# A change to a kernel

A Trainium2 kernel in raw Bass. Each change is traced through the code before it is run; then its result is given, and at the end why.

## The inputs

From the reference program:

~~~python
D_MODEL = 1024
BATCH = 1
SEQ = 256
DEPTH = 2
N_MIXERS = 2
N_A_LAYERS = (DEPTH + 1) // 2
N_B_LAYERS = DEPTH // 2
N_HEADS = 16
HEAD_DIM = 64
N_KV_HEADS = 4
GROUP = N_HEADS // N_KV_HEADS
IDX_HEADS = 8
IDX_DIM = 64
TOPK_MAX = 256
Q_BLOCK = 128
Q_W = N_HEADS * HEAD_DIM
KV_W = N_KV_HEADS * HEAD_DIM
IQ_W = IDX_HEADS * IDX_DIM
DSA_WIDTHS = (Q_W, KV_W, KV_W, IQ_W, IDX_DIM, IDX_HEADS)
DSA_IN = sum(DSA_WIDTHS)
DSA_SPLITS = tuple(int(s) for s in np.cumsum(DSA_WIDTHS)[:-1])
RWKV_HEAD = 64
RWKV_HEADS = D_MODEL // RWKV_HEAD
DECAY_LORA = 64
AAA_LORA = 64
GATE_LORA = 160
GN_EPS = 64e-5
D_FF = 2816
N_MOD = 9
RMS_EPS = 1e-6
kernel_name = "hybrid_dsa_rwkv7_macaron_adaln"
~~~

The reference program's inputs, by name, type and shape:

~~~text
x: float32 [1, 256, 1024]
c: float32 [1, 1024]
ada_w: float32 [2, 1024, 9216]
ada_b: float32 [2, 9216]
ffn_w_gu: float32 [2, 2, 1024, 5632]
ffn_w_down: float32 [2, 2, 2816, 1024]
dsa_w_in: float32 [1, 1024, 2120]
dsa_q_norm: float32 [1, 64]
dsa_k_norm: float32 [1, 64]
dsa_ik_norm: float32 [1, 64]
dsa_w_out: float32 [1, 1024, 1024]
rwkv_mu: float32 [1, 6, 1024]
rwkv_w_rkv: float32 [1, 3, 1024, 1024]
rwkv_w0: float32 [1, 1024]
rwkv_w1: float32 [1, 1024, 64]
rwkv_w2: float32 [1, 64, 1024]
rwkv_a0: float32 [1, 1024]
rwkv_a1: float32 [1, 1024, 64]
rwkv_a2: float32 [1, 64, 1024]
rwkv_g1: float32 [1, 1024, 160]
rwkv_g2: float32 [1, 160, 1024]
rwkv_k_k: float32 [1, 1024]
rwkv_k_a: float32 [1, 1024]
rwkv_r_k: float32 [1, 16, 64]
rwkv_ln_w: float32 [1, 1024]
rwkv_ln_b: float32 [1, 1024]
rwkv_w_out: float32 [1, 1024, 1024]
~~~

## The kernel

This version passes the check below. Parts that the changes do not touch are left out, as marked.

~~~python
from contextlib import ExitStack
import concourse.bass as bass
from concourse import mybir
P = 128
F32 = mybir.dt.float32
F32R = mybir.dt.float32r
BF16 = mybir.dt.bfloat16
ALU = mybir.AluOpType
ACT = mybir.ActivationFunctionType
AX = mybir.AxisListType
RMS_EPS = 1e-6
def trunk(nc, a, out):
    SEQ, D = a["x"].shape[1:]
# ... lines 14 to 24 left out
    CH = 32
    NC = SEQ // CH
# ... lines 27 to 44 left out
    ADA_DONE = tuple(sum(n for _, n in ADA_FFN[:f]) for f in range(4))
    ADA_DSA = 14
    ctx = ExitStack()
    with ctx:
# ... lines 49 to 75 left out
        ident = place("ident", [P, P])
# ... lines 77 to 85 left out
        chunk_decay = place("chunk_decay", [P, KD, NC])
# ... lines 87 to 171 left out
        kv = place("kv", [P, NC - 1, HALF], at=xT_at)
# ... lines 173 to 178 left out
        S = place("S", [P, KD, HD], at=r0 + 16 * K1)
# ... lines 180 to 188 left out
        bank = [ctx.enter_context(nc.psum_tensor(f"bank{i}", [P, HALF], F32)) for i in range(8)]
# ... lines 190 to 201 left out
        front_in = [[sem(f"front_in_{j}_{i}") for i in range(FRONT_PIECES[j])] for j in range(ADA_FRONT)]
# ... lines 203 to 282 left out
        wt_ready = sem("wt_ready")
        wt_out = sem("wt_out")
# ... lines 285 to 357 left out
        def _(sp):
# ... lines 359 to 403 left out
            def dsa():
# ... lines 405 to 408 left out
                for i, (c0, width, _) in enumerate(DSA_IN):
# ... lines 410 to 517 left out
        def _(pool):
            nc.gpsimd.memset(front_bias[:], 0.0).then_inc(consts, 1)
            nc.gpsimd.memset(stat[:, 8:9], RMS_EPS).then_inc(consts, 1)
            nc.gpsimd.memset(ident[:], 0.0).then_inc(consts, 1)
# ... lines 522 to 524 left out
            nc.gpsimd.affine_select(out=ident[:], in_=ident[:], compare_op=ALU.not_equal, fill=1.0, base=0,
# ... lines 526 to 557 left out
        def _(pe):
# ... lines 559 to 577 left out
            def turn_x(q, parts=range(4)):
                for i in parts:
                    pe.wait_ge(xn_ready, 4 * q + i + 1)
                    for k in range(4):
                        mm = nc.tensor.transpose(bank[4 + i][:, k * P:(k + 1) * P], xn[:, i % 2, k * P:(k + 1) * P],
                                                 ident[:])
# ... lines 584 to 588 left out
            def turn_tile(q, t):
                for d in range(2):
                    pe.wait_ge(xn_ready, 4 * q + 2 * t + d + 1)
                    for k in range(4):
                        mm = nc.tensor.transpose(bank[2 * t + d][:, k * P:(k + 1) * P], xn[:, d, k * P:(k + 1) * P], ident[:])
# ... lines 594 to 631 left out
            def turn_hidden(ub, half, first=False):
# ... lines 633 to 635 left out
                for t in range(2):
                    mm = nc.tensor.transpose(TB[half][:, t * P:(t + 1) * P], hid[:, half, t * P:(t + 1) * P], ident[:])
# ... lines 638 to 710 left out
            def dsa(q):
                for i, (_, width, _) in enumerate(DSA_IN):
# ... lines 713 to 723 left out
                def turn_group(g):
# ... lines 725 to 742 left out
                    for j, tile in enumerate(tiles):
                        mm = nc.tensor.transpose(bank[b][:, j * P:(j + 1) * P], tile, ident[:])
# ... lines 745 to 757 left out
                for i in range(2 * QH + 6):
# ... lines 759 to 767 left out
                    if 0 <= j < 2 * QH:
# ... lines 769 to 772 left out
                        for s in range(t + 1):
                            mm = nc.tensor.transpose(bank[4 + hh % 2][:, (t + s) * P:(t + s + 1) * P],
                                                     probs[:, j % 4, s * P:(s + 1) * P], ident[:])
# ... lines 776 to 791 left out
            def rwkv(q):
# ... lines 793 to 827 left out
                def turn_k(d):
# ... lines 829 to 831 left out
                    for dst, src in zip(into, (kk_toks[d], k_toks[d])):
                        for t in range(TT):
                            for j in range(4):
                                mm = nc.tensor.transpose(dst[t][:, j * P:(j + 1) * P], src[:, t, j * P:(j + 1) * P], ident[:])
                            mm.then_inc(turned, 1)
                def ba(d):
                    into = (bank[0], bank[1]) if d == 0 else TB
                    pe.wait_ge(ab_ready, d + 1)
                    for j in range(4):
                        for n in range(NC):
                            for e in range(2):
# ... lines 843 to 847 left out
                                if j == 3 and n == NC - 1:
                                    mm.then_inc(ba_ready, 1)
                def ak():
                    pe.wait_ge(ba_out, 2)
                    pe.wait_ge(kd_ready, 2)
                    for j in range(KD):
                        for n in range(NC):
                            for e in range(2):
# ... lines 856 to 860 left out
                                if j == KD - 1 and n == NC - 1:
# ... lines 862 to 878 left out
                def turn_r(d):
                    into = G if d == 0 else bank[2:4]
                    pe.wait_ge(proj_out, 10 + 2 * d)
                    for t in range(TT):
                        for j in range(4):
                            mm = nc.tensor.transpose(into[t][:, j * P:(j + 1) * P], r_tok[:, t, j * P:(j + 1) * P], ident[:])
# ... lines 885 to 929 left out
                for i in range(12):
                    what, t, d = i // 4, i // 2 % 2, i % 2
                    if i >= 4:
                        pe.wait_ge(tok_out, i - 3)
                    else:
                        pe.wait_ge(x1_out, i + 1)
                    for j in range(4):
                        mm = nc.tensor.transpose(ring[i % 4][:, j * P:(j + 1) * P],
                                                 srcs[what][:, 4 * d + j, t * P:(t + 1) * P], ident[:])
                    mm.then_inc(turned, 1)
                def pairs(t, into):
                    for j in range(KD):
                        for cc in range(4):
                            for i, sta in enumerate((bT, kdT)):
                                for e in range(2):
                                    part = (half_of(e), j, chunk_of(4 * t + cc))
                                    mm = nc.tensor.matmul(into[e][chunk_of(cc), (2 * j + i) * CH:(2 * j + i + 1) * CH],
                                                          sta[part], rT[part], start=True, stop=True,
                                                          tile_position=(e * HD, cc * CH))
                                    if j == KD - 1 and cc == 3 and i:
                                        mm.then_inc(pairs_mm, 1)
                pe.wait_ge(r_ready, 2)
                pairs(0, G)
                pairs(1, bank[2:4])
                pe.wait_ge(lora1_in, 5 * 16)
                for t in range(TT):
                    ts = slice(t * P, (t + 1) * P)
                    for d in range(2):
                        ds = slice(d * HALF, (d + 1) * HALF)
                        pe.wait_ge(tok_out, 9 + 2 * t + d)
                        nc.tensor.matmul(ring[2 * t + d][:], hid_g[:, 0, ts], g2[:, 0, ds], start=True, stop=False)
                        mm = nc.tensor.matmul(ring[2 * t + d][:], hid_g[0:GL - P, 1, ts], g2[0:GL - P, 1, ds],
                                              start=False, stop=True)
                        mm.then_inc(g_ready_rwkv, 1)
                def state_update(c, sta, values, out_bank):
                    t, cc = divmod(c, 4)
                    rows = chunk_of(cc)
                    for hh in range(RH):
                        e, j = hh % 2, hh // 2
                        mm = nc.tensor.matmul(out_bank[e * HD:(e + 1) * HD, j * HD:(j + 1) * HD],
                                              sta[rows, t, hs(hh)], values[rows, t, hs(hh)],
                                              start=j == 0, stop=j == KD - 1, skip_group_check=True,
                                              tile_position=(cc * CH, e * HD))
                    return mm
                for c in range(NC - 1):
                    if c < 4:
                        pe.wait_ge(g_out, c + 1)
                    else:
                        pe.wait_ge(kv_out, c - 3)
                    state_update(c, kd_tok, v_tok, ring[c % 4]).then_inc(kv_mm, 1)
                def outputs(t, what, values, into, chunks=range(4), first=False):
                    for _, _, mm in by_chunk(t, lambda rows, hh: rp[t][rows, hh, what, :],
                                             lambda rows, hh: values[rows, t, hs(hh)], into, chunks, first):
                        pass
                    return mm
                ys = [G, bank[0:2]]
                u0s = [bank[0:2], TB]
                pe.wait_ge(pairs_out, 4)
                outputs(0, 1, v_tok, ys[0], first=True)
                pe.wait_ge(pairs_out, 6)
                pe.wait_ge(rk_ready, 1)
                for t in range(TT):
                    for k in range(KD):
                        mm = nc.tensor.matmul(bank[2][:, t * RH + 2 * k:t * RH + 2 * k + 2],
                                              rk[:, k, t * P:(t + 1) * P], rk_heads[:, k, :], start=True, stop=True)
                mm.then_inc(bonus_ready, 1)
                def u0(t):
                    pe.wait_ge(inv_back[t], 4 * 16)
                    for j, e, mm in by_chunk(t, lambda rows, hh: inv[rows, t, hh, :], lambda rows, hh: U[rows, t, hs(hh)], u0s[t]):
                        if t == 0 and j == KD - 1:
                            mm.then_inc(u_mm, 1)
                def wt(t, cc, into):
                    rows = chunk_of(cc)
                    for hh in range(RH):
                        e, j = hh % 2, hh // 2
                        mm = nc.tensor.matmul(into[half_of(e), j * CH:(j + 1) * CH], a_tok[rows, t, hs(hh)], inv[rows, t, hh, :],
                                              start=True, stop=True, tile_position=(cc * CH, e * HD))
                    mm.then_inc(wt_ready, 1)
                pe.wait_ge(kv_out, NC - 1)
                u0(0)
# ... lines 1010 to 1015 stand in the diff
                    if c:
                        pe.wait_ge(s_ready, c)
                        for j in range(KD):
                            for e in range(2):
                                mm = nc.tensor.matmul(u0s[t][e][rows, j * HD:(j + 1) * HD], WT[half_of(e), j, ts],
                                                      S[half_of(e), j, :], start=False, stop=True, skip_group_check=True,
                                                      tile_position=(e * HD, cc * CH))
                                if j == KD - 1:
                                    mm.then_inc(u_mm, 1)
                        for j in range(KD):
                            for e in range(2):
# ... lines 1027 to 1032 stand in the diff
                    if c < NC - 1:
                        state_update(c, b_tok, U, bank[2]).then_inc(s_mm, 1)
                    mm = outputs(t, 0, U, ys[t], [cc])
                    if t == 1:
# ... lines 1037 to 1042 stand in the diff
                    if c < 4:
                        pe.wait_ge(wt_out, 2 if c == 0 else c + 4)
                        wt(1, c, bank[3])
                def turn_y(t, into):
                    for d in range(2):
                        pe.wait_ge(m_ready[t], d + 1)
                        for k in range(4):
                            mm = nc.tensor.transpose(into[d][:, k * P:(k + 1) * P],
                                                     y_tok[t][:, (4 * d + k) * P:(4 * d + k + 1) * P], ident[:])
                        mm.then_inc(turned, 1)
                turn_y(0, G)
                mixer_out(q, RWKV_OUT0, 1, m_split, lambda: turn_y(1, bank[2:4]))
            pe.wait_ge(consts, 6)
            pe.wait_ge(c_ready, 3)
            for j in range(3):
                front_products(j)
                front_total(j)
            ffn(0, 0)
            dsa(1)
            ffn(1, 2)
            ffn(2, 3)
            rwkv(4)
            ffn(3, 5)
        @block.scalar
        def _(act):
            def round_acc(v):
                act.wait_ge(ada_step, (v - ADA_FRONT) * KD + KD)
                nc.scalar.copy(acc_hi[:], ada_acc[:]).then_inc(acc_hi_ready, 1)
            def copy_mods(v, hv, spread):
                act.wait_ge(ada_sum, v + 1)
                nc.scalar.copy(mods[:, bass.ds(hv, 1), :].rearrange("p a n -> p (a n)"), spread[:]).then_inc(mods_ready, 1)
            def round_block(n, par, first=False, width=HALF, buf=raw, free=False, halves=range(2)):
                if not (first or free):
                    act.wait_ge(g_ready[1], n - 1)
                for i in halves:
                    act.wait_ge(raw_in[i], 32 * n + 32)
                    nc.scalar.copy(gu_hi[:, par, 4 * i:4 * i + 4, 0:width],
                                   buf[:, i, 0:4 * width].rearrange("p (k c) -> p k c", k=4)).then_inc(hi_ready[i], 1)
            def round_last(f):
                act.wait_ge(last_in, 16 * f + 16)
                nc.scalar.copy(last_hi[:], last_raw[:]).then_inc(last_hi_ready, 1)
            def round_down(f, ub, first):
                if not first:
                    act.wait_ge(d_done[1], ub)
                act.wait_ge(raw_in[2], 16 * (ub - f) + 16)
                nc.scalar.copy(dn_hi[:], raw[:, 2, :].rearrange("p (t d) -> p t d", t=2)
                               ).then_inc(hi_ready[2], 1)
            def silu(n, ub, half, first=False):
                act.wait_ge(g_ready[half], n + 1)
                if not first:
                    act.wait_ge(t_ready[half], ub)
                nc.scalar.activation(hid[:, half, :], G[half][:, 0:FB], ACT.Silu).then_inc(silu_done[half], 1)
            def round_hidden(ub, half, first=False):
                act.wait_ge(t_ready[half], ub + 1)
                if not first:
                    act.wait_ge(d_done[half], ub)
                nc.scalar.copy(hT_hi[:, half], TB[half][:, 0:2 * P].rearrange("p (t c) -> p t c", t=2)
                               ).then_inc(hT_hi_ready[half], 1)
            def turned_x(i):
                act.wait_ge(xn_turned, i + 1)
                d, t = divmod(i, 2)
                nc.scalar.copy(xT_hi[:, 4 * d:4 * d + 4, t * P:(t + 1) * P],
                               bank[4 + i][:].rearrange("p (k c) -> p k c", k=4)).then_inc(xT_hi_ready, 1)
            def squares_of_h(q):
                act.wait_ge(h_in, 16)
                for t in range(TT):
                    if q:
                        act.wait_ge(h_ready, 4 * q if t else 4 * q - (1 if q in (2, 5) else 2))
                    if t:
                        act.wait_ge(half_square, t)
                    nc.scalar.activation(junk[:], h[:, t, :], ACT.Square,
                                         accum_out=stat[:, t:t + 1]).then_inc(half_square, 1)
            def root_table():
                nc.scalar.activation(stat[:, 9:10], stat[:, 8:9], ACT.Sqrt)
            def deviation(q, t):
                for d in range(2):
                    act.wait_ge(h_ready, 4 * (q - 1) + 2 * t + d + 1)
                    act.wait_ge(half_square, 4 * q - 2 + 2 * t + d)
                    nc.scalar.activation(junk[:, d * HALF:(d + 1) * HALF], h[:, t, d * HALF:(d + 1) * HALF], ACT.Square,
                                         accum_out=stat[:, 10 + 2 * t + d:11 + 2 * t + d]).then_inc(half_square, 1)
# ... lines 1123 to 1134 left out
            def dsa(q):
# ... lines 1136 to 1141 left out
                for i, (_, width, dst) in enumerate(DSA_IN):
# ... lines 1143 to 1170 left out
                for i, (b, _, _) in enumerate(SCORES):
# ... lines 1172 to 1200 left out
            def rwkv(q):
# ... lines 1202 to 1305 left out
                for c in range(NC - 1):
# ... lines 1307 to 1311 left out
                def wt_out_of(c, src):
                    act.wait_ge(wt_ready, c + 1)
                    nc.scalar.copy(WT[:, :, c * CH:(c + 1) * CH], src[:, 0:KD * CH].rearrange("p (j c) -> p j c", c=CH)
                                   ).then_inc(wt_out, 1)
# ... lines 1316 to 1329 left out
                for c in range(NC):
# ... lines 1331 to 1446 left out
        def _(dve):
# ... lines 1448 to 1582 left out
            def rwkv(q):
# ... lines 1584 to 1677 left out
                def b_to_end():
                    per_chunk = lambda x: x[:].rearrange("p k (n c) -> p k n c", c=CH)
                    nc.vector.tensor_tensor(per_chunk(b_end), per_chunk(bT),
                                            chunk_decay[:].unsqueeze(3).broadcast_to([P, KD, NC, CH]), ALU.mult
# ... lines 1682 to 1811 left out
                for c in range(NC):
# ... lines 1813 to 1817 left out
                    if c < NC - 1:
# ... lines 1819 to 1941 left out
            def dsa(q):
# ... lines 1943 to 1982 left out
                for i, (_, t, heads) in enumerate(SCORES):
# ... lines 1984 to 1999 left out
                for t in range(TT):
                    keys = score[:, t, 0:(t + 1) * P]
                    dve.wait_ge(score_masked, t + 1)
                    for _ in range(TOPK // 8):
# ... lines 2004 to 2070 left out
~~~

## The check

Each version is built for the chip and then run in the instruction-level simulator with its race detector on. The run must end, and the outputs must be finite and agree with the reference within bounds. A version can fail by a data race, a semaphore race, a deadlock, NaN or inf, wrong values, a read of memory that it has not written, or a refusal by the build. The simulator fills memory that was never written with NaN and refuses most reads of bytes that still belong to an earlier tile.

## Change 1, to the kernel above

~~~diff
--- before.py
+++ after.py
@@ -1010,6 +1010,10 @@
                 pe.wait_ge(bonus_out, 1)
                 for cc, into in enumerate(bank[2:4] + TB):
                     wt(0, cc, into)
+                def stay_awake(n):
+                    for _ in range(n):
+                        nc.tensor.matmul(bank[3][:, 0:2 * P], ident[:].bitcast(BF16)[:, 0:P], ident[:].bitcast(BF16),
+                                         start=True, stop=True)
                 for c in range(NC):
                     t, cc = divmod(c, 4)
                     rows, ts = chunk_of(cc), chunk_of(c)
@@ -1027,6 +1031,10 @@
                                 nc.tensor.matmul(ys[t][e][rows, j * HD:(j + 1) * HD], rT[half_of(e), j, ts],
                                                  S[half_of(e), j, :], start=t == 1 and j == 0, stop=True,
                                                  skip_group_check=True, tile_position=(e * HD, cc * CH))
+                    if c == 4:
+                        pe.wait_ge(wt_out, 8)
+                    if c >= 4:
+                        stay_awake(4)
                     pe.wait_ge(u_ready, 2 * c + 2)
                     if c == 0:
                         pe.wait_ge(wt_out, 1)
@@ -1037,6 +1045,8 @@
                         mm = outputs(t, 1, v_tok, ys[t], [cc])
                     if cc == 3:
                         mm.then_inc(ys_ready, 1)
+                    if 4 <= c < NC - 1:
+                        stay_awake(4)
                     if c == 0:
                         pe.wait_ge(wt_out, 4)
                         u0(1)
~~~

### Trace

1. Hunk 1 defines `stay_awake(n)`: n matmuls writing `bank[3][:, 0:2 * P]`, reading `ident` bitcast to BF16, no semaphore. Hunk 2 adds `pe.wait_ge(wt_out, 8)` at c == 4, and `stay_awake(4)` for c = 4..7 before the `u_ready` wait. Hunk 3 adds `stay_awake(4)` for c = 4..6 after the outputs.

2. Operands. `ident` is `[P, P]`; `bank` and `nc.psum_tensor(..., F32)` are F32. The `place` default dtype is not printed, but `ident[:]` goes through transposes of activation tiles as a 4-byte identity, and the new slice needs 4-byte elements. Viewed as 2-byte elements, a row holds 256. Stationary `[128, 128]`, moving `[128, 256]`, output `[128, 256]`: contraction 128, columns 256, 1024 bytes per partition, inside one 2 KiB bank. fp32 output from TensorE is legal.

3. Values. 1.0 in fp32 is 0x3F800000, whose halves as BF16 are 0 and 1.0; zeros stay zeros. Are the bytes written? Pool's `memset` and `affine_select` fill `ident`, and PE passes `pe.wait_ge(consts, 6)` before anything. It remains live, since `turn_y` reads it after the loop. No NaN can arise from it.

4. Who else has bank 3 when c = 4 begins? `wt(0, cc, into)` over `bank[2:4] + TB` puts chunk 1 into bank 3. Then at the end of trips c = 0..3, `wt(1, c, bank[3])` writes it four more times, behind waits 2, 5, 6, 7. Each is drained by ACT's `wt_out_of`, `nc.scalar.copy(WT[...], src[...])`, adding 1 to `wt_out`. Total: 4 + 4 = 8 copies, and the eighth reads bank 3. Can the first stay_awake hit that bank while ACT still reads it? `wt_out >= 8` stands just before it, so the last reader has finished. This closes the PE/ACT bank collision the Trainium skill warns about on its PSUM page.

5. Is 8 reachable at that place? `wt_ready` receives its eighth increment from `wt(1, 3, bank[3])` at the end of trip 3, ahead of trip 4 on PE. ACT's copy 7 needs that and whatever precedes it in ACT's stream. ACT's loop `for c in range(NC)` is left out in part, so the exact position is unseen. Before the wait, trip 4 has issued its S-correction matmuls with their `u_mm` increments, so an ACT wait on trip 4's `u_mm` can still be met; only a wait on trip 4's `s_mm` or later would form a cycle. In the printed code wt(1, 1) at trip 1 already requires copy 4 done, one trip after its matmuls; the same lag applied to copy 7 falls in trip 4. The printed lines show no cycle. `wt_out` has only the one incrementing place shown, so 8 has one meaning.

6. Other uses of bank 3 during c = 4..7. `state_update` goes to `bank[2]`; `ys` are G and `bank[0:2]`; `u0s` are `bank[0:2]` and TB. The bonus lies in `bank[2]` and `bonus_out` is awaited earlier. `wt` into bank 3 stops at c = 3. Could start=True clear another group's bits? The zero region is the bank itself, so bank 2's and TB's partial sums are untouched.

7. Row tiles. `wt(1, 3, bank[3])` uses row tile 96 and the new matmul uses the full array; do two TensorE writes overlap in bank 3? The `wt_out >= 8` wait follows completion of the former, through `wt_ready` and ACT's copy. Among themselves the new matmuls use one tile, and matmuls complete in program order by the TensorE page.

8. Trips. c = 4: wait 8, four matmuls, `u_ready >= 10`, state update, outputs, four more. c = 5: the same without the new wait. c = 7: four before `u_ready >= 16`, none after, since 7 < 7 is false. Increments on `mm.then_inc(ys_ready, 1)` still attach to the outputs' `mm`, because `stay_awake` does not rebind it.

9. After the loop, `turn_y(1, bank[2:4])` writes `bank[3]` by full transposes from the same queue, overwriting columns 0..511, and its reader waits on `turned`, raised by a later PE instruction. The junk is never read.

10. Weighing: the riskiest access is the first write to bank 3 at c = 4, closed by `pe.wait_ge(wt_out, 8)`. The remaining doubt is ACT's unseen ordering of copy 7. The forecast is a pass.

Verdict before the run: it passes the check (chance of passing: 86 in 100).

### Result

The version passed the check. It also gave the right result on a Trainium2 chip.

## Why change 1 passed

A near version failed with a data race:

~~~text
PsumBankConflict: PSUM bank conflict (core 0): PE WRITE(bank3) and the earlier Activation READ(bank3) both use PSUM bank 3, partitions 0-31, and nothing orders them: the earlier instruction is Activation instruction #574 and engine PE is only synchronized with Activation instructions through #573.
Prior Instruction I-8240 : ACT TensorCopy wait:S[wt_ready]>=8 out=[dt.float32@WT_140_set+224:[[2048, 128], [256, 8], [1, 32]]] in=[dt.float32@bank3_set:[[512, 128], [1, 256]]]  update:S[wt_out]++1
[cut]
~~~

From that version to this one:

~~~diff
--- before.py
+++ after.py
@@ -1032,4 +1032,6 @@
                                                  S[half_of(e), j, :], start=t == 1 and j == 0, stop=True,
                                                  skip_group_check=True, tile_position=(e * HD, cc * CH))
+                    if c == 4:
+                        pe.wait_ge(wt_out, 8)
                     if c >= 4:
                         stay_awake(4)
~~~

The riskiest place is the first `stay_awake(4)` at c == 4, where PE writes `bank[3][:, 0:2 * P]`. The last earlier use of that bank is `wt(1, 3, bank[3])`, issued at the end of trip 3 and drained on ACT by `nc.scalar.copy(WT[:, :, c * CH:(c + 1) * CH], ...)`, which reads columns 0 to 255. That copy waits for `wt_ready` to reach 8 and raises `wt_out` to 8. The added `pe.wait_ge(wt_out, 8)` therefore holds PE until the read has finished.

The near version differs only in lacking that `if c == 4` wait. Its message names the pair: a PE write of bank 3 against the ACT copy with `wait:S[wt_ready]>=8`, whose input is bank 3 and which updates `wt_out`. PE was synchronized only through the ACT instruction before it, #573 against #574.

The deciding rule is in the message and on the Trainium skill's PSUM page: two engines on one bank and quadrant need ordering, and the hardware does not arbitrate. Later trips are safe because no `wt` into bank 3 follows c = 3, and `turn_y(1, bank[2:4])` overwrites the bank from the same PE queue. The operands are finite: fp32 1.0 split into BF16 halves gives 0 and 1.0.

The trace in hindsight. Step 4 decided it: copy count 4 + 4 = 8, the eighth reading bank 3, and the wait for 8 just ahead of the first new write. The near version's message confirms exactly that pair.

Step 5 leaned on left-out lines of ACT's loop for the position of the eighth copy; the run's end settles that the wait is reachable. Step 2 left the dtype of `ident` to an unprinted default; the build and the pass settle that the bitcast is accepted.

To carry over. When filler matmuls are put into a PSUM bank that another engine has been draining, find that engine's last read of the bank and check that PE waits for the count this read raises before the first filler.
